# A change to a kernel

A Trainium2 kernel in raw Bass. Each change is traced through the code before it is run; then its result is given, and at the end why.

## The inputs

From the reference program:

~~~python
D_MODEL = 1024
BATCH = 1
SEQ = 1024
DEPTH = 1
D_FF = 2816
RMS_EPS = 1e-6
SUBLN_EPS = 1e-5
CONV_WIDTH = 4
DN_HEADS = 8
DN_HEAD_DIM = 64
DN_WIDTH = DN_HEADS * DN_HEAD_DIM
DN_CHUNK = 64
DIFF_HEADS = 4
DIFF_HEAD_DIM = 64
DIFF_V_DIM = 2 * DIFF_HEAD_DIM
DIFF_QK_WIDTH = DIFF_HEADS * 2 * DIFF_HEAD_DIM
DIFF_V_WIDTH = DIFF_HEADS * DIFF_V_DIM
Q_BLOCK = 128
N_BRANCHES = 2
IN_SPLIT_SIZES = (3 * DN_WIDTH, DN_WIDTH, DN_HEADS, DN_HEADS, DIFF_QK_WIDTH, DIFF_QK_WIDTH, DIFF_V_WIDTH, N_BRANCHES * D_MODEL)
W_IN_COLS = sum(IN_SPLIT_SIZES)
kernel_name = "hybrid_gdn_diffattn_macaron"
~~~

The reference program's inputs, by name, type and shape:

~~~text
x: float32 [1, 1024, 1024]
ffn1_norm: float32 [1, 1024]
ffn1_w_gate: float32 [1, 1024, 2816]
ffn1_w_up: float32 [1, 1024, 2816]
ffn1_w_down: float32 [1, 2816, 1024]
mix_norm: float32 [1, 1024]
w_in: float32 [1, 1024, 5648]
conv_qkv: float32 [1, 4, 1536]
dn_a_log: float32 [1, 8]
dn_dt_bias: float32 [1, 8]
dn_out_norm: float32 [1, 64]
diff_lambda_q1: float32 [1, 64]
diff_lambda_k1: float32 [1, 64]
diff_lambda_q2: float32 [1, 64]
diff_lambda_k2: float32 [1, 64]
diff_subln: float32 [1, 128]
w_branch_a: float32 [1, 512, 1024]
w_branch_b: float32 [1, 512, 1024]
w_out: float32 [1, 1024, 1024]
ffn2_norm: float32 [1, 1024]
ffn2_w_gate: float32 [1, 1024, 2816]
ffn2_w_up: float32 [1, 1024, 2816]
ffn2_w_down: float32 [1, 2816, 1024]
final_norm: float32 [1024]
~~~

## The kernel

This version passes the check below. Parts that the changes do not touch are left out, as marked.

~~~python
from contextlib import ExitStack
import concourse.bass as bass
from concourse import mybir
F32 = mybir.dt.float32
F32R = mybir.dt.float32r
ACT = mybir.ActivationFunctionType
ALU = mybir.AluOpType
AX_X = mybir.AxisListType.X
P = 128
D_MODEL = 1024
T = 1024
DC = D_MODEL // P
# ... lines 13 to 17 left out
DN_HEADS = 8
HP = DN_HEADS // 2
DN_W = DN_HEADS * HD
CH = 64
NCH = T // CH
# ... lines 23 to 35 left out
BETA_ROW = 32
class Core:
    def __init__(self, nc, ctx):
        self.nc = nc
        self.ctx = ctx
        self.n = 0
        self.sems = []
    def sb(self, ctx, name, shape, dt=F32):
        self.n += 1
        return ctx.enter_context(self.nc.sbuf_tensor(f"{name}_{self.n}", shape, dt))
# ... lines 46 to 52 left out
    def ps(self, ctx, name, shape):
        self.n += 1
        return ctx.enter_context(self.nc.psum_tensor(f"{name}_{self.n}", shape, F32))
# ... lines 56 to 64 left out
    for h, bank in enumerate(banks):
        pe.matmul(bank, w_hi, x_hi[:, h * HALF:(h + 1) * HALF], start=start, stop=False)
    for h, bank in enumerate(banks):
        pe.matmul(bank, w_hi, x_lo[:, h * HALF:(h + 1) * HALF], start=False, stop=False)
    for h, bank in enumerate(banks):
        last = pe.matmul(bank, w_lo, x_hi[:, h * HALF:(h + 1) * HALF], start=False, stop=stop)
# ... lines 71 to 90 left out
    c.ident2 = c.sb(per, "ident2", [P, CH])
# ... lines 92 to 153 left out
def norm_phase(core, which, out=None):
# ... lines 155 to 165 left out
    with ExitStack() as ctx:
# ... lines 167 to 177 left out
        def _(act):
# ... lines 179 to 185 left out
            if out is None:
                for k in range(DC):
                    act.wait_ge(scaled, k + 1)
                    act.activation(c.n_hi[:, k, :], nrm[:, k % NB, :], ACT.Copy).then_inc(hi_made, 1)
# ... lines 190 to 209 left out
        def _(dve):
# ... lines 211 to 213 left out
            for k in range(DC):
                if k >= NB:
                    dve.wait_ge(lo_made, k - NB + 1)
                dve.scalar_tensor_tensor(out=nrm[:, k % NB, :], in0=c.xT[:, k, :], scalar=gain[:, k:k + 1],
                                         in1=rstd[:], op0=ALU.mult, op1=ALU.mult).then_inc(scaled, 1)
                if out is None and k >= 1:
                    dve.wait_ge(hi_made, k)
                    dve.tensor_tensor(c.n_lo[:, k - 1, :], nrm[:, (k - 1) % NB, :], c.n_hi[:, k - 1, :].bitcast(F32),
                                      ALU.subtract).then_inc(lo_made, 1)
            if out is None:
                dve.wait_ge(hi_made, DC)
                dve.tensor_tensor(c.n_lo[:, DC - 1, :], nrm[:, (DC - 1) % NB, :],
                                  c.n_hi[:, DC - 1, :].bitcast(F32), ALU.subtract).then_inc(lo_made, 1)
# ... lines 227 to 243 left out
def ffn_phase(core, w_gate, w_up, w_down):
    nc, c = core.nc, core
    PAIRS = FC // 2
    with ExitStack() as ctx:
# ... lines 248 to 270 left out
        def _(sp):
            def load(i, k, src, first=False):
                if not first:
                    sp.wait_ge(ring.lo_made, tile(i, k) - 2)
                sp.dma_start(ring.raw[:, slot(k)], src).then_inc(ring.landed[slot(k)], 16)
# ... lines 276 to 289 left out
        def _(act):
            def hi(i, k, first=False):
# ... lines 292 to 296 left out
                act.activation(ring.hi[:, slot(k)], ring.raw[:, slot(k)], ACT.Copy).then_inc(ring.hi_made, 1)
# ... lines 298 to 302 left out
            def h_split(i, j):
                act.wait_ge(h_made, 2 * i + j + 1)
                act.activation(h_hi[:, j, :], h_raw[:, j, :], ACT.Copy).then_inc(h_hi_made, 1)
# ... lines 306 to 330 left out
        def _(dve):
            def lo(i, k):
                dve.wait_ge(ring.hi_made, tile(i, k) + 1)
                dve.tensor_tensor(ring.lo[:, slot(k)], ring.raw[:, slot(k)], ring.hi[:, slot(k)].bitcast(F32),
                                  ALU.subtract).then_inc(ring.lo_made, 1)
            def gated(i, j):
                dve.wait_ge(silu_done, 2 * i + j + 1)
                dve.wait_ge(product_done, 4 * i + 2 * j + 2)
                dve.tensor_tensor(h_raw[:, j, :], sg[:], ps_u[:].rearrange("p h t -> p (h t)"),
                                  ALU.mult).then_inc(h_made, 1)
            def h_rest(i, j):
                dve.wait_ge(h_hi_made, 2 * i + j + 1)
                dve.tensor_tensor(h_lo[:, j, :], h_raw[:, j, :], h_hi[:, j, :].bitcast(F32),
                                  ALU.subtract).then_inc(h_lo_made, 1)
            def add_down(i):
                for d in range(DC):
                    dve.wait_ge(down_done, DC * i + d + 1)
                    dve.scalar_tensor_tensor(out=c.xT[:, d, :], in0=ps_d[:, d % 2].rearrange("p h t -> p (h t)"),
                                             scalar=0.5, in1=c.xT[:, d, :], op0=ALU.mult,
                                             op1=ALU.add).then_inc(added, 1)
# ... lines 351 to 420 left out
def past(engine, sem, value):
    if not (isinstance(value, int) and value <= 0):
        engine.wait_ge(sem, value)
def wait_apart(engine, sem, value):
    engine.wait_ge(sem, value)
    engine.nop(nofuse=True)
def mixer_setup(core, a):
    nc, c, per = core.nc, core, core.ctx
    c.masks = c.sb(per, "masks", [P, 7, CH])
# ... lines 430 to 436 left out
    with ExitStack() as ctx:
# ... lines 438 to 443 left out
        cut = c.sem("masks_cut")
        step = c.sem("lam_step")
# ... lines 446 to 449 left out
        def _(sp):
            for kind in range(3):
                for hp in range(HP):
                    col = kind * DN_W + hp * P
# ... lines 454 to 469 left out
        def _(pool):
            made = [0]
            def select(view, op, fill, base, pattern, mult):
                pool.wait_ge(cut, made[0])
                pool.affine_select(out=view, in_=view, compare_op=op, fill=fill, base=base, pattern=pattern,
                                   channel_multiplier=mult).then_inc(cut, 1)
                made[0] += 1
            pool.memset(wide[:], 1.0).then_inc(cut, 1)
            pool.memset(c.sel[:], 0.0).then_inc(cut, 1)
# ... lines 479 to 489 left out
            for kind in range(2):
                view = c.sel[BETA_ROW * kind:BETA_ROW * kind + 2 * DN_HEADS].rearrange("r h (b q) -> r h b q", b=2)
                select(view, ALU.not_equal, 1.0, -DN_HEADS * kind, [[-2, HP], [-1, 2], [0, CH]], 1)
        N_CUT = 2 + 18 + 2 + 2
        @block.vector
        def _(dve):
# ... lines 496 to 501 left out
            dve.tensor_scalar(c.branch_gain[:, 1:2], c.branch_gain[:, 1:2], 1.0 - LAM_INIT, None, ALU.mult)
            for m in range(2):
                dve.tensor_tensor(lam_in[:, m, :], lam_in[:, 2 * m, :], lam_in[:, 2 * m + 1, :],
                                  ALU.mult).then_inc(step, 1)
                dve.wait_ge(step, m + 1)
            dve.tensor_reduce(lam_sum[:, 0:2], lam_in[:, 0:2, :], AX_X, ALU.add).then_inc(step, 1)
            dve.wait_ge(exped, 1)
            dve.tensor_tensor(lam_sum[:, 2:3], lam_sum[:, 1:2], lam_sum[:, 0:1], ALU.subtract).then_inc(step, 1)
            dve.wait_ge(step, 4)
            dve.tensor_scalar(lam_sum[:, 3:4], lam_sum[:, 2:3], -LAM_INIT, None, ALU.add).then_inc(step, 1)
            dve.wait_ge(lam_ready, 1)
            dve.tensor_copy(c.neg_lam[:], lam_ps[:, 0:1])
            dve.wait_ge(cut, N_CUT)
            dve.tensor_tensor(c.masks[:], wide[:, :, 0:CH], wide[:, :, CH:P], ALU.add)
            dve.wait_ge(exped, 2)
            dve.tensor_scalar(c.neg_a[:], c.neg_a[:], -1.0, None, ALU.mult)
        @block.scalar
        def _(act):
            act.wait_ge(step, 3)
            act.activation(lam_sum[:, 0:2], lam_sum[:, 0:2], ACT.Exp).then_inc(exped, 1)
            act.wait_ge(loaded, 16 * N_LOADS)
            act.activation(c.neg_a[:], c.neg_a[:], ACT.Exp).then_inc(exped, 1)
        @block.tensor
        def _(pe):
            pe.wait_ge(step, 5)
            pe.matmul(lam_ps[:, 0:1], c.ones[0:1, :], lam_sum[:, 3:4], start=True, stop=True).then_inc(lam_ready, 1)
def column_tiles(w, first, count):
    return w[0, :, first:first + count * P].rearrange("(k p) (f c) -> f p k c", p=P, c=P)
def project(pe, core, ring, slot, banks):
    for d in range(DC):
        last = three_pass(pe, banks, ring.hi[:, slot, d], ring.lo[:, slot, d], core.n_hi[:, d], core.n_lo[:, d],
                          d == 0, d == DC - 1)
    return last
def dn_project_phase(core, a, qkv, gc, beta):
    nc, c = core.nc, core
    with ExitStack() as ctx:
# ... lines 538 to 542 left out
        ps_x = c.ps(ctx, "ps_proj", [P, 3, NH, HALF])
        ps_s = c.ps(ctx, "ps_sum", [P, NH, HALF])
# ... lines 545 to 562 left out
        def _(sp):
            def load(i, kind):
                past(sp, ring.lo_made, 3 * i + kind - 2)
# ... lines 566 to 568 left out
            with sp.Fori(1, HP) as i:
# ... lines 570 to 574 left out
        def _(act):
            def hi(i, kind):
                act.wait_ge(ring.landed[kind], 16 * i + 16)
                past(act, projected, 3 * i + kind - 2)
                act.activation(ring.hi[:, kind], ring.raw[:, kind], ACT.Copy).then_inc(ring.hi_made, 1)
            def root_of(i, kind):
                act.wait_ge(head_summed, 2 * i + kind + 1)
                past(act, normed, 2 * i + kind)
                act.activation(root[:], flat(ps_s[:]), ACT.Sqrt, bias=c.eps[:, 0:1]).then_inc(rooted, 1)
            def pair(i, last=False):
                for kind in range(3):
# ... lines 586 to 588 left out
                    past(act, conv_step, 4 * (3 * i + kind))
                    act.activation(pad[:, CONV - 1:], flat(ps_x[:, kind]), ACT.Copy).then_inc(padded, 1)
# ... lines 591 to 594 left out
                    if kind < 2:
                        past(act, head_summed, 2 * i + kind)
# ... lines 597 to 601 left out
            with act.Fori(1, HP - 1) as i:
                pair(i)
            pair(HP - 1, True)
            R = 2 * DN_HEADS
            ab = flat(ps_x[0:R, 0])
            act.wait_ge(projected, NT + 1)
            act.wait_ge(normed, 2 * HP)
            act.activation(pad[0:R, 0:T], ab, ACT.Identity, bias=c.dt_bias[:]).then_inc(gate_act, 1)
            act.activation(beta, ab, ACT.Sigmoid).then_inc(gate_act, 1)
            act.wait_ge(gate_act, 1)
            act.activation(acc[0:R, :], pad[0:R, 0:T], ACT.Abs).then_inc(gate_act, 1)
            act.wait_ge(gate_act, 3)
            act.activation(sq[0:R, :], acc[0:R, :], ACT.Exp, scale=-1.0).then_inc(gate_act, 1)
            act.wait_ge(gate_act, 4)
            act.activation(root[0:R, :], sq[0:R, :], ACT.Ln, bias=1.0).then_inc(gate_act, 1)
        @block.vector
        def _(dve):
            def lo(i, kind):
                dve.wait_ge(ring.hi_made, 3 * i + kind + 1)
                dve.tensor_tensor(ring.lo[:, kind], ring.raw[:, kind], ring.hi[:, kind].bitcast(F32),
                                  ALU.subtract).then_inc(ring.lo_made, 1)
            def normalise(i, kind):
# ... lines 624 to 628 left out
                dve.scalar_tensor_tensor(out=x, in0=x, scalar=(HD ** -0.5 if kind == 0 else 1.0), in1=root[:],
                                         op0=ALU.mult, op1=ALU.mult).then_inc(normed, 1)
            def pair(i, last=False):
                for kind in range(3):
# ... lines 633 to 637 left out
                    past(dve, silu_done, 3 * i + kind)
                    dve.tensor_scalar(acc[:], pad[:, CONV - 1:], w(CONV - 1), None, ALU.mult).then_inc(conv_step, 1)
                    for tap in range(CONV - 1):
                        dve.wait_ge(conv_step, s0 + tap + 1)
                        dve.scalar_tensor_tensor(out=acc[:], in0=pad[:, tap:tap + T], scalar=w(tap), in1=acc[:],
                                                 op0=ALU.mult, op1=ALU.add).then_inc(conv_step, 1)
# ... lines 644 to 649 left out
            pair(0)
            with dve.Fori(1, HP - 1) as i:
                pair(i)
            pair(HP - 1, True)
            R = 2 * DN_HEADS
            dve.wait_ge(gate_act, 5)
            dve.scalar_tensor_tensor(out=root[0:R, :], in0=pad[0:R, 0:T], scalar=0.0, in1=root[0:R, :], op0=ALU.max,
                                     op1=ALU.add).then_inc(gate_step, 1)
            dve.memset(acc[0:R, :], 1.0).then_inc(gate_step, 1)
            dve.wait_ge(gate_step, 2)
            dve.memset(acc[0:R, :].rearrange("r (n s) -> r n s", s=CH)[:, :, 0:1], 0.0).then_inc(gate_step, 1)
            dve.tensor_scalar(root[0:R, :], root[0:R, :], c.neg_a[:], None, ALU.mult).then_inc(gate_step, 1)
            dve.wait_ge(gate_step, 4)
            dve.tensor_tensor_scan(gc, acc[0:R, :], root[0:R, :], 0.0, ALU.mult, ALU.add)
        @block.tensor
        def _(pe):
            def tile(i, kind):
                pe.wait_ge(ring.lo_made, 3 * i + kind + 1)
                past(pe, padded, 3 * i + kind - 2)
                project(pe, c, ring, kind, [ps_x[:, kind, 0], ps_x[:, kind, 1]]).then_inc(projected, 1)
            def head_sum(i, kind):
                pe.wait_ge(squared, 2 * i + kind + 1)
                past(pe, rooted, 2 * i + kind)
                for h in range(NH):
                    last = pe.matmul(ps_s[:, h], c.head_ones[:], sq[:, h * HALF:(h + 1) * HALF], start=True, stop=True)
                last.then_inc(head_summed, 1)
            def pair(i):
                tile(i, 0)
                tile(i, 1)
                head_sum(i, 0)
                tile(i, 2)
                head_sum(i, 1)
            pair(0)
            with pe.Fori(1, HP) as i:
                pair(i)
            tile(HP, 0)
def dn_phase(core, qkv, gc, beta):
# ... lines 687 to 737 stand in the diff
                for h in range(2):
                    r = slice(h * CH, (h + 1) * CH)
# ... lines 740 to 881 stand in the diff
    with ExitStack() as ctx:
        ring = Ring(c, ctx, 3)
        q, k = c.sb(ctx, "q", [P, T]), c.sb(ctx, "k", [P, T])
        v = c.sb(ctx, "v", [P, NQ, P])
        bias = c.sb(ctx, "bias", [P, T])
        sc = c.sb(ctx, "scores", [P, 2, 2, T])
        pT = c.sb(ctx, "probs_t", [P, NQ, P])
        neg_max = c.sb(ctx, "neg_max", [P, 2, 2])
        total = c.sb(ctx, "total", [P, 2, 2])
        ps_s = c.ps(ctx, "ps_scores", [P, 2, NH, HALF])
        ps_t = c.ps(ctx, "ps_turned", [P, 2, 4, P])
        ps_o = c.ps(ctx, "ps_out", [P, 2, HALF])
        s = {n: c.sem(n) for n in (
            "bias", "projected", "evacuated", "v_turned", "v_made", "scored", "biased", "maxed", "negated",
            "exped", "inverted", "combining", "combined", "turned", "pT_made", "o_ps", "o_made")}
        block = ctx.enter_context(nc.Block())
        kinds = [column_tiles(a["w_in"], off, DF_HEADS) for off in (OFF_Q, OFF_K, OFF_V)]
        flat = lambda x: x.rearrange("p h t -> p (h t)")
        NTB = sum((i // 4) + 1 for i in range(NQ))
        tb0 = [sum((j // 4) + 1 for j in range(i)) for i in range(NQ + 1)]
        @block.sync
        def _(sp):
            def load(h, kind):
                past(sp, ring.lo_made, 3 * h + kind - 2)
                sp.dma_start(ring.raw[:, kind], kinds[kind][h]).then_inc(ring.landed[kind], 16)
            for kind in range(3):
                load(0, kind)
            with sp.Fori(1, DF_HEADS) as h:
                for kind in range(3):
                    load(h, kind)
        @block.gpsimd
        def _(pool):
            pool.iota(bias[:], pattern=[[1, T]], base=-(T - P), channel_multiplier=-1,
                      allow_small_or_imprecise_dtypes=True).then_inc(s["bias"], 1)
            pool.wait_ge(s["bias"], 1)
            pool.affine_select(out=bias[:], in_=bias[:], compare_op=ALU.is_ge, fill=NEG, base=T - P,
                               pattern=[[-1, T]], channel_multiplier=1).then_inc(s["bias"], 1)
        @block.tensor
        def _(pe):
            def head(h):
                for kind in range(3):
                    pe.wait_ge(ring.lo_made, 3 * h + kind + 1)
                    if kind < 2:
                        past(pe, s["biased"], 2 * NQ * h)
# ... lines 926 to 929 left out
                past(pe, s["pT_made"], NTB * h)
                for g in range(2):
                    for j in range(4):
                        kb = 4 * g + j
                        last = pe.transpose(ps_t[:, g, j], sc[:, 0, 0, kb * P:(kb + 1) * P], c.ident[:])
                    last.then_inc(s["v_turned"], 1)
                def scores(i):
# ... lines 937 to 945 left out
                    last.then_inc(s["scored"], 1)
                scores(0)
                pe.wait_ge(s["v_made"], 2 * h + 2)
                for i in range(NQ):
# ... lines 950 to 952 left out
                    for g in range(i // 4 + 1):
# ... lines 954 to 956 left out
                        for j in range(min(4, i + 1 - 4 * g)):
                            kb = 4 * g + j
                            last = pe.transpose(ps_t[:, g, j], sc[:, i % 2, 0, kb * P:(kb + 1) * P], c.ident[:])
                        last.then_inc(s["turned"], 1)
                    pe.wait_ge(s["pT_made"], NTB * h + tb0[i + 1])
                    past(pe, s["o_made"], NQ * h + i - 1)
                    for kb in range(i + 1):
                        last = pe.matmul(ps_o[:, i % 2, 0:P], v[:, kb], pT[:, kb], start=(kb == 0), stop=(kb == i))
                    last.then_inc(s["o_ps"], 1)
            head(0)
            with pe.Fori(1, DF_HEADS) as h:
                head(h)
        @block.scalar
        def _(act):
            def hi(h, kind):
                act.wait_ge(ring.landed[kind], 16 * h + 16)
                past(act, s["projected"], 3 * h + kind - 2)
                act.activation(ring.hi[:, kind], ring.raw[:, kind], ACT.Copy).then_inc(ring.hi_made, 1)
            def head(h, last=False):
                hi(h, 2)
                for kind, dst, scale in ((0, q[:], HD ** -0.5), (1, k[:], 1.0), (2, sc[:, 0, 0, :], 1.0)):
                    act.wait_ge(s["projected"], 3 * h + kind + 1)
                    if kind == 0:
                        past(act, s["o_ps"], NQ * h)
                    act.activation(dst, flat(ps_s[:, kind % 2]), ACT.Copy, scale=scale).then_inc(s["evacuated"], 1)
# ... lines 982 to 984 left out
                def exps(i):
                    act.wait_ge(s["negated"], NQ * h + i + 1)
                    for m in range(2):
                        act.activation(sc[:, i % 2, m, 0:(i + 1) * P], sc[:, i % 2, m, 0:(i + 1) * P], ACT.Exp,
                                       bias=neg_max[:, i % 2, m:m + 1],
                                       accum_out=total[:, i % 2, m:m + 1]).then_inc(s["exped"], 1)
                def take_turned(i):
                    for g in range(i // 4 + 1):
                        w = min(4, i + 1 - 4 * g)
                        act.wait_ge(s["turned"], NTB * h + tb0[i] + g + 1)
                        past(act, s["o_ps"], NQ * h + i)
                        act.activation(pT[:, 4 * g:4 * g + w], ps_t[:, g, 0:w], ACT.Copy).then_inc(s["pT_made"], 1)
                def take_out(i):
                    wait_apart(act, s["o_ps"], NQ * h + i + 1)
                    act.activation(obT[:, h, i * P:(i + 1) * P], ps_o[:, i % 2, 0:P], ACT.Copy).then_inc(s["o_made"], 1)
# ... lines 1000 to 1010 left out
            with act.Fori(1, DF_HEADS - 1) as h:
# ... lines 1012 to 1014 left out
        def _(dve):
            def lo(h, kind):
                dve.wait_ge(ring.hi_made, 3 * h + kind + 1)
                dve.tensor_tensor(ring.lo[:, kind], ring.raw[:, kind], ring.hi[:, kind].bitcast(F32),
                                  ALU.subtract).then_inc(ring.lo_made, 1)
            def head(h, last=False):
# ... lines 1021 to 1027 left out
                def bias_and_max(i):
                    n = (i + 1) * P
                    dve.wait_ge(s["scored"], NQ * h + i + 1)
                    if i >= 2:
                        dve.wait_ge(s["turned"], NTB * h + tb0[i - 1])
                    for m in range(2):
                        dve.scalar_tensor_tensor(out=sc[:, i % 2, m, 0:n], in0=bias[:, T - n:T],
                                                 scalar=c.slopes[:, bass.ts(h, 1)],
                                                 in1=flat(ps_s[:, m])[:, 0:n], op0=ALU.mult,
                                                 op1=ALU.add).then_inc(s["biased"], 1)
                    dve.wait_ge(s["biased"], 2 * NQ * h + 2 * i + 2)
                    dve.tensor_reduce(neg_max[:, i % 2], sc[:, i % 2, :, 0:n], AX_X, ALU.max).then_inc(s["maxed"], 1)
                    dve.wait_ge(s["maxed"], NQ * h + i + 1)
                    dve.tensor_scalar(neg_max[:, i % 2], neg_max[:, i % 2], -1.0, None, ALU.mult).then_inc(s["negated"], 1)
                def combine(i):
# ... lines 1043 to 1047 left out
                    dve.tensor_scalar(w[:, 1:2], w[:, 1:2], c.neg_lam[:], None, ALU.mult).then_inc(s["combining"], 1)
                    dve.wait_ge(s["combining"], 3 * (NQ * h + i) + 2)
                    dve.tensor_scalar(sc[:, i % 2, 1, 0:n], sc[:, i % 2, 1, 0:n], w[:, 1:2], None,
                                      ALU.mult).then_inc(s["combining"], 1)
                    dve.wait_ge(s["combining"], 3 * (NQ * h + i) + 3)
                    dve.scalar_tensor_tensor(out=sc[:, i % 2, 0, 0:n], in0=sc[:, i % 2, 0, 0:n], scalar=w[:, 0:1],
                                             in1=sc[:, i % 2, 1, 0:n], op0=ALU.mult,
                                             op1=ALU.add).then_inc(s["combined"], 1)
# ... lines 1056 to 1063 left out
            with dve.Fori(0, DF_HEADS - 1) as h:
                head(h)
            head(DF_HEADS - 1, True)
def branch_norm_phase(core, a, raw, lo_parts, hi_parts):
    nc, c = core.nc, core
    with ExitStack() as ctx:
# ... lines 1070 to 1074 left out
        ps_z = c.ps(ctx, "ps_z", [P, NH, HALF])
        ps_s = c.ps(ctx, "ps_sum", [P, NH, HALF])
# ... lines 1077 to 1100 left out
        def _(act):
            def hi(t):
                act.wait_ge(ring.landed[t % 2], 16 * (t // 2) + 16)
                past(act, s["z_ps"], t - 1)
                act.activation(ring.hi[:, t % 2], ring.raw[:, t % 2], ACT.Copy).then_inc(ring.hi_made, 1)
            hi(0)
            hi(1)
            for t in range(HP):
                for b in range(2):
# ... lines 1110 to 1123 left out
                    act.activation(hi_parts[b][:, t, :], val[:], ACT.Copy).then_inc(s["hi"], 1)
        @block.vector
        def _(dve):
            def lo(t):
                dve.wait_ge(ring.hi_made, t + 1)
                dve.tensor_tensor(ring.lo[:, t % 2], ring.raw[:, t % 2], ring.hi[:, t % 2].bitcast(F32),
                                  ALU.subtract).then_inc(ring.lo_made, 1)
# ... lines 1131 to 1133 left out
            for t in range(HP):
                for b in range(2):
# ... lines 1136 to 1142 left out
                    ins = dve.scalar_tensor_tensor(out=out, in0=raw[b][:, t, :], scalar=c.branch_gain[:, b:b + 1],
                                                   in1=root[:], op0=ALU.mult, op1=ALU.mult)
                    if b == 0:
                        ins.then_inc(s["dve"], 1)
# ... lines 1147 to 1149 left out
                        ins = dve.tensor_tensor(out, out, gate[:], ALU.mult)
                    ins.then_inc(s["value"], 1)
                    dve.wait_ge(s["hi"], j + 1)
                    dve.tensor_tensor(lo_parts[b][:, t, :], val[:], hi_parts[b][:, t, :].bitcast(F32),
                                      ALU.subtract).then_inc(s["lo"], 1)
                    if b == 0 and t + 2 < HP:
                        lo(t + 2)
def merge_phase(core, a, o_hi, o_lo):
    nc, c = core.nc, core
    with ExitStack() as ctx:
# ... lines 1160 to 1186 left out
        def _(sp):
            def load(d, kind, src):
# ... lines 1189 to 1193 left out
                else:
                    sp.dma_start(ring.raw[:, slot], src).then_inc(ring.landed[slot], 16)
# ... lines 1196 to 1206 left out
        def _(act):
            def split(slot, landed):
                act.wait_ge(ring.landed[slot], landed)
                act.activation(ring.hi[:, slot], ring.raw[:, slot], ACT.Copy).then_inc(ring.hi_made, 1)
# ... lines 1211 to 1222 left out
            def gate(d, b, dst):
                act.wait_ge(s["gates"], 2 * d + b + 1)
                past(act, s["m_lo"], d)
                act.activation(dst[:], flat(ps_g[:]), ACT.Sigmoid).then_inc(s["sig"], 1)
            def merged(d):
                act.wait_ge(s["mul"], 3 * d + 3)
                past(act, s["out_ps"], NO * d)
                act.activation(m_hi[:], ga[:], ACT.Copy).then_inc(s["m_hi"], 1)
# ... lines 1231 to 1238 left out
            def chunk(d, last=False):
                hi(d, GA)
                hi(d, GB)
                gate(d, 0, ga)
                if not last:
                    hi(d + 1, BR)
                else:
                    split(1, 48 * DC - 16)
                gate(d, 1, gb)
                if not last:
                    hi(d + 1, OUT)
                merged(d)
# ... lines 1251 to 1254 left out
        def _(dve):
            def lo(t, slot):
                dve.wait_ge(ring.hi_made, t + 1)
                dve.tensor_tensor(ring.lo[:, slot], ring.raw[:, slot], ring.hi[:, slot].bitcast(F32),
                                  ALU.subtract).then_inc(ring.lo_made, 1)
            def gated(d, b, dst):
                dve.wait_ge(s["sig"], 2 * d + b + 1)
                dve.tensor_tensor(dst[:], dst[:], flat(ps_y[:, b]), ALU.mult).then_inc(s["mul"], 1)
            def merged(d):
                dve.wait_ge(s["mul"], 3 * d + 2)
                dve.tensor_tensor(ga[:], ga[:], gb[:], ALU.add).then_inc(s["mul"], 1)
            def merged_lo(d):
                dve.wait_ge(s["m_hi"], d + 1)
                dve.tensor_tensor(m_lo[:], ga[:], m_hi[:].bitcast(F32), ALU.subtract).then_inc(s["m_lo"], 1)
            def add_out(d):
                for e in range(DC):
                    for h in range(NH):
                        dve.wait_ge(s["out_ps"], NO * d + NH * e + h + 1)
                        x = c.xT[:, e, h * HALF:(h + 1) * HALF]
                        dve.tensor_tensor(x, x, ps_d[:, h], ALU.add).then_inc(s["added"], 1)
# ... lines 1275 to 1283 left out
            def chunk(d, last=False):
                lo(4 * d + 1, 1)
                add_out(d - 1)
                lo(4 * d + 2, 0)
                gated(d, 0, ga)
                lo(4 * d + 3, 1)
                gated(d, 1, gb)
                merged(d)
                if not last:
                    lo(4 * d + 4, 0)
                merged_lo(d)
# ... lines 1295 to 1339 left out
def mixer(core, a):
    nc, c = core.nc, core
    with ExitStack() as ctx:
        SH = [P, HP, T]
        q_hi, qT = c.sb_shared(ctx, "oa", SH)
        with ExitStack() as dn:
            kT, vT = c.sb(dn, "kT", SH), c.sb(dn, "vT", SH)
            gc_beta = c.sb(dn, "gc_beta", [BETA_ROW + 2 * DN_HEADS, T])
            gc, beta = gc_beta[0:2 * DN_HEADS, :], gc_beta[BETA_ROW:, :]
# ... lines 1349 to 1362 left out
        core = Core(nc, ctx)
# ... lines 1364 to 1399 left out
~~~

## The check

Each version is built for the chip and then run in the instruction-level simulator with its race detector on. The run must end, and the outputs must be finite and agree with the reference within bounds. A version can fail by a data race, a semaphore race, a deadlock, NaN or inf, wrong values, a read of memory that it has not written, or a refusal by the build. The simulator fills memory that was never written with NaN and refuses most reads of bytes that still belong to an earlier tile. The race detector takes semaphore waits and drains, with what follows from them, as order. Queue order serves between TensorE's matmuls and transposes, except in the row-tile case below; on another engine it does not order a compute instruction's write after an earlier compute instruction's read, whatever the distance. It also counts as data races, when nothing orders them, two engines on one PSUM bank and 32-partition quadrant, reads included; two matmuls from different row tiles of one tiling mode into one bank and quadrant; and two Pool instructions in which different Q7 cores both read or both write the same 16 partitions, the cores being counted from each operand's start partition. A wait on an engine's compute instruction covers its earlier compute instructions. Most reads of SBUF or PSUM bytes last written under another tensor's name are refused, padding included.

## Change 1, to the kernel above

~~~diff
--- before.py
+++ after.py
@@ -687,51 +687,55 @@
     nc, c = core.nc, core
     qT, kT, vT = qkv
     R = 2 * DN_HEADS
-    SM = [P, HP, CH]
+    C2 = 2
+    UN = C2 * HP
+    STEPS = NCH // C2
+    SM = [P, UN, CH]
     with ExitStack() as ctx:
         sb = lambda name, shape=SM: c.sb(ctx, name, shape)
         kc, qc, vc = sb("kc"), sb("qc"), sb("vc")
-        rows = sb("gc_beta_chunk", [BETA_ROW + R, CH])
+        rows = sb("gc_beta_chunk", [BETA_ROW + R, C2 * CH])
         gcc, bcc = rows[0:R, :], rows[BETA_ROW:, :]
-        diag = sb("diag", [P, 2 * HP, CH])
-        col = sb("col", [P, 2 * HP])
-        expo = sb("expo", [P, 3, HP])
-        kb, rel, egb, at, attT, qd = sb("kb"), sb("rel"), sb("egb"), sb("at"), sb("attT"), sb("qd")
-        lev = sb("lev", [P, 6, HP, CH])
+        diag = sb("diag", [P, 2, UN, CH])
+        col = sb("col", [P, 2, UN])
+        expo = sb("expo", [P, 3, UN])
+        kb, rel, at, attT = sb("kb"), sb("rel"), sb("at"), sb("attT")
+        qd = sb("qd")
+        lev = sb("lev", [P, 6, UN, CH])
         U, W, M = sb("U"), sb("W"), sb("M")
-        bsc, kbe, kd, vb = sb("bsc", [P, HP]), sb("kbe"), sb("kd"), sb("vb")
-        wtn, vnew, o_nat, S = sb("wtn"), sb("vnew"), sb("o_nat"), sb("S")
-        psA = c.ps(ctx, "ps_bcast", [P, 2, HP, CH])
-        psB = c.ps(ctx, "ps_nat", [P, 2, HP, CH])
-        psC = c.ps(ctx, "ps_att", [P, 2, HP, CH])
-        psD = c.ps(ctx, "ps_W", [P, 2, HP, CH])
-        psE = c.ps(ctx, "ps_M", [P, 2, HP, CH])
-        psF = c.ps(ctx, "ps_F", [P, 2, HP, CH])
-        psG = c.ps(ctx, "ps_G", [P, 2, HP, CH])
-        psH = c.ps(ctx, "ps_oT", [P, 2, HP, CH])
+        bsc, kbe, kd, vb = sb("bsc", [P, UN]), sb("kbe"), sb("kd"), sb("vb")
+        wtn = sb("wtn")
+        vnew, o_nat = sb("vnew", [P, HP, CH]), sb("o_nat")
+        S = sb("state", [P, 2, HP, CH])
+        psA, psB, psC, psD, psE, psF, psG, psH = (
+            c.ps(ctx, f"ps_{n}", SM) for n in ("gc", "k_nat", "v_nat", "att", "M", "beta", "step", "oT"))
         s = {n: c.sem(n) for n in (
             "cut", "bcast", "nat", "kb_made", "scored", "decayed", "small_exp", "U_made", "lev_made",
             "W_ps", "W_made", "M_ps", "M_made", "step_ps", "step_taken", "dve", "wt_ps", "wt_made", "kbe_made",
-            "vnew_ps", "vnew_made", "o_ps", "o_made", "dS_ps", "S_made", "oT_ps", "oT_made", "q_made")}
+            "vnew_ps", "vnew_made", "o_ps", "o_made", "dS_ps", "S_faded", "S_made", "oT_ps", "oT_made", "q_made")}
         block = ctx.enter_context(nc.Block())
         bc = lambda x: x.unsqueeze(2).broadcast_to([P, x.shape[1], CH])
-        over = lambda m: m.unsqueeze(1).broadcast_to([P, HP, CH])
+        over = lambda m: m.unsqueeze(1).broadcast_to([P, UN, CH])
+        pair_of = lambda x, m: x[:, :, bass.ts(m, C2 * CH)].rearrange("p h (c s) -> p c h s", c=C2)
+        units = lambda x: x[:].rearrange("p (c h) s -> p c h s", c=C2)
+        of_chunk = lambda x, i: x[:, i * HP:(i + 1) * HP]
         DV_DIAG, DV_COL, DV_REL = 1, 2, 7
         DV = 14
         LV = 5
         @block.gpsimd
         def _(pool):
-            def chunk(n):
-                past(pool, s["oT_ps"], n)
-                sl = bass.ts(n, CH)
-                for i, (dst, src) in enumerate(((gcc, gc[:, sl]), (bcc, beta[:, sl]), (kc[:], kT[:, :, sl]),
-                                                (qc[:], qT[:, :, sl]), (vc[:], vT[:, :, sl]))):
+            def step(m):
+                past(pool, s["scored"], m)
+                past(pool, s["q_made"], m)
+                sl = bass.ts(m, C2 * CH)
+                for i, (dst, src) in enumerate(((gcc, gc[:, sl]), (bcc, beta[:, sl]), (units(kc), pair_of(kT, m)),
+                                                (units(qc), pair_of(qT, m)), (units(vc), pair_of(vT, m)))):
                     if i < 3:
-                        past(pool, s["cut"], 5 * n + i)
+                        past(pool, s["cut"], 5 * m + i)
                     pool.tensor_copy(dst, src).then_inc(s["cut"], 1)
-            chunk(0)
-            with pool.Fori(1, NCH) as n:
-                chunk(n)
+            step(0)
+            with pool.Fori(1, STEPS) as m:
+                step(m)
         @block.tensor
         def _(pe):
             def stacked(out, lhs, rhs, start=True, stop=True):
@@ -740,142 +744,163 @@
                     last = pe.matmul(out[r], lhs[r], rhs[r], start=start, stop=stop)
                 return last
             def each(out, lhs, rhs):
-                for hp in range(HP):
-                    last = stacked(out[:, hp], lhs[:, hp], rhs if rhs is c.ident2 else rhs[:, hp])
+                for u in range(out.shape[1]):
+                    last = stacked(out[:, u], lhs[:, u], rhs if rhs is c.ident2 else rhs[:, u])
                 return last
-            def chunk(n):
-                first = isinstance(n, int) and n == 0
-                pe.wait_ge(s["cut"], 5 * n + 2)
-                past(pe, s["S_made"], 2 * n + 1 if not first else 0)
+            def step(m):
+                pe.wait_ge(s["cut"], 5 * m + 2)
+                past(pe, s["S_made"], C2 * m + 1 if not isinstance(m, int) else 0)
                 for kind, row in ((0, gcc), (1, bcc)):
                     pick = c.sel[BETA_ROW * kind:BETA_ROW * kind + R]
-                    for hp in range(HP):
-                        last = pe.matmul((psA[:, 0], psF[:, 1])[kind][:, hp], pick[:, hp], row, start=True, stop=True)
+                    for u in range(UN):
+                        i = u // HP
+                        last = pe.matmul((psA, psF)[kind][:, u], pick[:, u % HP], row[:, i * CH:(i + 1) * CH],
+                                         start=True, stop=True)
                 last.then_inc(s["bcast"], 1)
-                wait_apart(pe, s["cut"], 5 * n + 5)
-                each(psB[:, 0], kc, c.ident2)
-                each(psB[:, 1], vc, c.ident2).then_inc(s["nat"], 1)
-                each(psC[:, 0], kc, qc)
-                wait_apart(pe, s["kb_made"], n + 1)
-                each(psC[:, 1], kc, kb).then_inc(s["scored"], 1)
-                wait_apart(pe, s["U_made"], n + 1)
-                each(psD[:, 0], U, c.ident2).then_inc(s["W_ps"], 1)
-                pe.wait_ge(s["W_made"], n + 1)
-                wait_apart(pe, s["lev_made"], n + 1)
+                wait_apart(pe, s["cut"], 5 * m + 5)
+                each(psB, kc, c.ident2)
+                each(psC, vc, c.ident2).then_inc(s["nat"], 1)
+                each(psD, kc, qc)
+                wait_apart(pe, s["kb_made"], m + 1)
+                each(psE, kc, kb).then_inc(s["scored"], 1)
+                pe.wait_ge(s["small_exp"], 2 * m + 2)
+                wait_apart(pe, s["U_made"], m + 1)
+                each(psA, U, c.ident2).then_inc(s["W_ps"], 1)
+                pe.wait_ge(s["W_made"], m + 1)
+                wait_apart(pe, s["lev_made"], m + 1)
                 for lv in range(1, LV + 1):
-                    k = LV * n + lv
+                    k = LV * m + lv
                     if lv > 1:
                         wait_apart(pe, s["step_taken"], k - 1)
-                    each(psE[:, 0], lev[:, lv], W).then_inc(s["M_ps"], 1)
+                    each(psE, lev[:, lv], W).then_inc(s["M_ps"], 1)
                     wait_apart(pe, s["M_made"], k)
-                    last = each(psF[:, 0], M, U)
+                    last = each(psF, M, U)
                     if lv < LV:
-                        last = each(psG[:, 0], U, M)
+                        last = each(psG, U, M)
                     last.then_inc(s["step_ps"], 1)
-                pe.wait_ge(s["step_taken"], LV * n + LV)
-                wait_apart(pe, s["kbe_made"], n + 1)
-                each(psE[:, 0], kbe, U).then_inc(s["wt_ps"], 1)
-                pe.wait_ge(s["wt_made"], n + 1)
-                wait_apart(pe, s["S_made"], 2 * n + 1)
-                for hp in range(HP):
-                    stacked(psG[:, 0, hp], U[:, hp], vb[:, hp], True, False)
-                    last = stacked(psG[:, 0, hp], wtn[:, hp], S[:, hp], False, True)
-                last.then_inc(s["vnew_ps"], 1)
-                pe.wait_ge(s["vnew_made"], n + 1)
-                wait_apart(pe, s["q_made"], n + 1)
-                for hp in range(HP):
-                    stacked(psF[:, 0, hp], qd[:, hp], S[:, hp], True, False)
-                    last = stacked(psF[:, 0, hp], attT[:, hp], vnew[:, hp], False, True)
-                last.then_inc(s["o_ps"], 1)
-                each(psD[:, 0], kd, vnew).then_inc(s["dS_ps"], 1)
-                past(pe, s["oT_made"], n)
-                wait_apart(pe, s["o_made"], n + 1)
-                each(psH[:, 0], o_nat, c.ident2).then_inc(s["oT_ps"], 1)
-            chunk(0)
-            with pe.Fori(1, NCH) as n:
-                chunk(n)
+                pe.wait_ge(s["step_taken"], LV * m + LV)
+                wait_apart(pe, s["kbe_made"], m + 1)
+                each(psE, kbe, U).then_inc(s["wt_ps"], 1)
+                pe.wait_ge(s["wt_made"], m + 1)
+                for i in range(C2):
+                    k = C2 * m + i
+                    wait_apart(pe, s["S_made"], k + 1)
+                    for hp in range(HP):
+                        u = i * HP + hp
+                        stacked(psG[:, u], U[:, u], vb[:, u], True, False)
+                        last = stacked(psG[:, u], wtn[:, u], S[:, i, hp], False, True)
+                    last.then_inc(s["vnew_ps"], 1)
+                    pe.wait_ge(s["q_made"], m + 1)
+                    wait_apart(pe, s["vnew_made"], k + 1)
+                    each(of_chunk(psA, i), of_chunk(kd, i), vnew).then_inc(s["dS_ps"], 1)
+                    for hp in range(HP):
+                        u = i * HP + hp
+                        bank = (psF, psD)[i]
+                        stacked(bank[:, u], qd[:, u], S[:, i, hp], True, False)
+                        last = stacked(bank[:, u], attT[:, u], vnew[:, hp], False, True)
+                    last.then_inc(s["o_ps"], 1)
+                past(pe, s["oT_made"], m)
+                wait_apart(pe, s["o_made"], C2 * m + C2)
+                each(psH, o_nat, c.ident2).then_inc(s["oT_ps"], 1)
+            step(0)
+            with pe.Fori(1, STEPS) as m:
+                step(m)
         @block.scalar
         def _(act):
-            def chunk(n):
-                act.wait_ge(s["dve"], DV * n + DV_REL)
+            def step(m):
+                act.wait_ge(s["dve"], DV * m + DV_REL)
                 act.activation(expo[:], expo[:], ACT.Exp).then_inc(s["small_exp"], 1)
-                act.activation(egb[:], psA[:, 0], ACT.Exp).then_inc(s["small_exp"], 1)
                 act.activation(rel[:], rel[:], ACT.Exp).then_inc(s["decayed"], 1)
-                act.wait_ge(s["W_ps"], n + 1)
-                act.activation(W[:], psD[:, 0], ACT.Copy).then_inc(s["W_made"], 1)
+                act.activation(qd[:], psA[:], ACT.Exp).then_inc(s["small_exp"], 1)
+                act.wait_ge(s["W_ps"], m + 1)
+                act.activation(W[:], psA[:], ACT.Copy).then_inc(s["W_made"], 1)
                 for lv in range(1, LV + 1):
-                    act.wait_ge(s["M_ps"], LV * n + lv)
-                    act.activation(M[:], psE[:, 0], ACT.Copy).then_inc(s["M_made"], 1)
-                act.wait_ge(s["wt_ps"], n + 1)
-                act.activation(wtn[:], psE[:, 0], ACT.Copy, scale=-1.0).then_inc(s["wt_made"], 1)
-                act.wait_ge(s["vnew_ps"], n + 1)
-                act.activation(vnew[:], psG[:, 0], ACT.Copy).then_inc(s["vnew_made"], 1)
-                act.wait_ge(s["o_ps"], n + 1)
-                act.activation(o_nat[:], psF[:, 0], ACT.Copy).then_inc(s["o_made"], 1)
-            chunk(0)
-            with act.Fori(1, NCH) as n:
-                chunk(n)
+                    act.wait_ge(s["M_ps"], LV * m + lv)
+                    act.activation(M[:], psE[:], ACT.Copy).then_inc(s["M_made"], 1)
+                act.wait_ge(s["wt_ps"], m + 1)
+                act.activation(wtn[:], psE[:], ACT.Copy, scale=-1.0).then_inc(s["wt_made"], 1)
+                for i in range(C2):
+                    act.wait_ge(s["vnew_ps"], C2 * m + i + 1)
+                    past(act, s["o_ps"], C2 * m + i)
+                    act.activation(vnew[:], of_chunk(psG, i), ACT.Copy).then_inc(s["vnew_made"], 1)
+                    act.wait_ge(s["o_ps"], C2 * m + i + 1)
+                    act.activation(of_chunk(o_nat, i), of_chunk((psF, psD)[i], i), ACT.Copy).then_inc(s["o_made"], 1)
+            step(0)
+            with act.Fori(1, STEPS) as m:
+                step(m)
         @block.vector
         def _(dve):
-            def chunk(n):
-                k = [0]
-                first = isinstance(n, int) and n == 0
-                def step(ins):
+            def step(m):
+                n = [0]
+                def ordered(ins):
                     ins.then_inc(s["dve"], 1)
-                    k[0] += 1
+                    n[0] += 1
                 def own(count):
-                    dve.wait_ge(s["dve"], DV * n + count)
-                dve.wait_ge(s["bcast"], n + 1)
-                dve.wait_ge(s["cut"], 5 * n + 5)
-                dve.tensor_tensor(diag[:, 0:HP], psA[:, 0], over(c.ident2[:]), ALU.mult)
-                step(dve.tensor_tensor(diag[:, HP:], psF[:, 1], over(c.ident2[:]), ALU.mult))
-                dve.tensor_tensor(kb[:], kc[:], psF[:, 1], ALU.mult).then_inc(s["kb_made"], 1)
+                    dve.wait_ge(s["dve"], DV * m + count)
+                dve.wait_ge(s["bcast"], m + 1)
+                dve.wait_ge(s["cut"], 5 * m + 5)
+                dve.tensor_tensor(diag[:, 0], psA[:], over(c.ident2[:]), ALU.mult)
+                ordered(dve.tensor_tensor(diag[:, 1], psF[:], over(c.ident2[:]), ALU.mult))
+                dve.tensor_tensor(kb[:], kc[:], psF[:], ALU.mult).then_inc(s["kb_made"], 1)
                 own(DV_DIAG)
-                step(dve.tensor_reduce(col[:], diag[:], AX_X, ALU.add))
+                ordered(dve.tensor_reduce(col[:], diag[:], AX_X, ALU.add))
                 own(DV_COL)
-                last_gc = psA[:, 0, :, CH - 1]
-                step(dve.tensor_copy(expo[:, 0, :], col[:, 0:HP]))
-                step(dve.tensor_tensor(expo[:, 1, :], last_gc, col[:, 0:HP], ALU.subtract))
-                step(dve.tensor_copy(expo[:, 2, :], last_gc))
-                step(dve.tensor_tensor(rel[:], psA[:, 0], bc(col[:, 0:HP]), ALU.subtract))
+                last_gc = psA[:, :, CH - 1]
+                ordered(dve.tensor_copy(expo[:, 0, :], col[:, 0]))
+                ordered(dve.tensor_tensor(expo[:, 1, :], last_gc, col[:, 0], ALU.subtract))
+                ordered(dve.tensor_copy(expo[:, 2, :], last_gc))
+                ordered(dve.tensor_tensor(rel[:], psA[:], bc(col[:, 0]), ALU.subtract))
                 own(6)
-                step(dve.tensor_scalar(rel[:], rel[:], 0.0, None, ALU.min))
-                dve.wait_ge(s["small_exp"], 2 * n + 2)
-                step(dve.tensor_tensor(bsc[:], col[:, HP:], expo[:, 0, :], ALU.mult))
-                dve.wait_ge(s["decayed"], n + 1)
-                step(dve.tensor_tensor(rel[:], rel[:], over(c.masks[:, 6]), ALU.mult))
+                ordered(dve.tensor_scalar(rel[:], rel[:], 0.0, None, ALU.min))
+                dve.wait_ge(s["decayed"], m + 1)
+                ordered(dve.tensor_tensor(rel[:], rel[:], over(c.masks[:, 6]), ALU.mult))
+                own(8)
+                dve.wait_ge(s["scored"], m + 1)
+                ordered(dve.tensor_tensor(at[:], psE[:], rel[:], ALU.mult))
                 own(9)
-                dve.wait_ge(s["scored"], n + 1)
-                step(dve.tensor_tensor(at[:], psC[:, 1], rel[:], ALU.mult))
+                ordered(dve.tensor_tensor(lev[:, 0], at[:], over(c.masks[:, 0]), ALU.mult))
                 own(10)
-                step(dve.tensor_tensor(lev[:, 0], at[:], over(c.masks[:, 0]), ALU.mult))
-                own(11)
                 dve.tensor_tensor(U[:], over(c.ident2[:]), lev[:, 0], ALU.subtract).then_inc(s["U_made"], 1)
                 for lv in range(1, LV + 1):
                     last = dve.tensor_tensor(lev[:, lv], at[:], over(c.masks[:, lv]), ALU.mult)
                 last.then_inc(s["lev_made"], 1)
-                step(dve.tensor_tensor(attT[:], psC[:, 0], rel[:], ALU.mult))
-                dve.tensor_tensor(qd[:], qc[:], egb[:], ALU.mult).then_inc(s["q_made"], 1)
-                dve.wait_ge(s["nat"], n + 1)
-                step(dve.tensor_tensor(kd[:], psB[:, 0], bc(expo[:, 1, :]), ALU.mult))
-                step(dve.tensor_tensor(vb[:], psB[:, 1], bc(col[:, HP:]), ALU.mult))
-                dve.tensor_tensor(kbe[:], psB[:, 0], bc(bsc[:]), ALU.mult).then_inc(s["kbe_made"], 1)
+                def rest():
+                    ordered(dve.tensor_tensor(attT[:], psD[:], rel[:], ALU.mult))
+                    dve.wait_ge(s["small_exp"], 2 * m + 2)
+                    ordered(dve.tensor_tensor(bsc[:], col[:, 1], expo[:, 0, :], ALU.mult))
+                    dve.tensor_tensor(qd[:], qc[:], qd[:], ALU.mult).then_inc(s["q_made"], 1)
+                    yield
+                    ordered(dve.tensor_tensor(kd[:], psB[:], bc(expo[:, 1, :]), ALU.mult))
+                    ordered(dve.tensor_tensor(vb[:], psC[:], bc(col[:, 1]), ALU.mult))
+                    yield
+                    own(12)
+                    dve.tensor_tensor(kbe[:], psB[:], bc(bsc[:]), ALU.mult).then_inc(s["kbe_made"], 1)
+                    yield
+                gaps = rest()
                 for lv in range(1, LV + 1):
-                    dve.wait_ge(s["step_ps"], LV * n + lv)
+                    if lv <= 3:
+                        next(gaps)
+                    dve.wait_ge(s["step_ps"], LV * m + lv)
                     if lv < LV:
-                        dve.tensor_tensor(W[:], W[:], psG[:, 0], ALU.subtract)
-                    dve.tensor_tensor(U[:], U[:], psF[:, 0], ALU.subtract).then_inc(s["step_taken"], 1)
-                dve.wait_ge(s["dS_ps"], n + 1)
-                dve.tensor_tensor(S[:], S[:], bc(expo[:, 2, :]), ALU.mult).then_inc(s["S_made"], 1)
-                dve.wait_ge(s["S_made"], 2 * n + 2)
-                dve.tensor_tensor(S[:], S[:], psD[:, 0], ALU.add).then_inc(s["S_made"], 1)
-                dve.wait_ge(s["oT_ps"], n + 1)
-                dve.tensor_copy(qT[:, :, bass.ts(n, CH)], psH[:, 0]).then_inc(s["oT_made"], 1)
-                assert k[0] == DV
+                        dve.tensor_tensor(W[:], W[:], psG[:], ALU.subtract)
+                    dve.tensor_tensor(U[:], U[:], psF[:], ALU.subtract).then_inc(s["step_taken"], 1)
+                for i in range(C2):
+                    k = C2 * m + i
+                    fade = bc(expo[:, 2, i * HP:(i + 1) * HP])
+                    after = S[:, 1 - i]
+                    past(dve, s["o_ps"], k)
+                    dve.wait_ge(s["S_made"], k + 1)
+                    dve.tensor_tensor(after, S[:, i], fade, ALU.mult).then_inc(s["S_faded"], 1)
+                    dve.wait_ge(s["S_faded"], k + 1)
+                    dve.wait_ge(s["dS_ps"], k + 1)
+                    dve.tensor_tensor(after, after, of_chunk(psA, i), ALU.add).then_inc(s["S_made"], 1)
+                dve.wait_ge(s["oT_ps"], m + 1)
+                dve.tensor_copy(pair_of(qT, m), units(psH)).then_inc(s["oT_made"], 1)
+                assert n[0] == DV, n
             dve.memset(S[:], 0.0).then_inc(s["S_made"], 1)
-            chunk(0)
-            with dve.Fori(1, NCH) as n:
-                chunk(n)
+            step(0)
+            with dve.Fori(1, STEPS) as m:
+                step(m)
 def attention_phase(core, a, obT):
     nc, c = core.nc, core
     NQ = T // P
~~~

### Trace

1. Hunks in order.
- Shapes: `UN` = 8, `STEPS` = 8, `SM` = [128, 8, 64]. `egb` goes, `S` gets two slots, `vnew` stays at 4 units. `rows` becomes [48, 128]. Six of the eight PSUM tensors are renamed, and semaphore `S_faded` is new.
- Views: `pair_of`, `units`, `of_chunk`; `over` covers 8 units.
- Pool: `oT_ps` wait replaced by `scored` and `q_made`; three copies take 4-D views.
- Tensor: `psA` holds gc, then the U transpose, then dS; `psE` scores, M and wt; `psF`/`psD` outputs; a two-chunk inner loop.
- Scalar: exp of `psA` goes into `qd`; two vnew/out pairs.
- Vector: reordered chain, `rest()` spread over levels 1 to 3, `nat` wait removed, state ping-pong.

2. Space. Each PSUM tensor is 8*64*4 = 2048 B, one bank, so eight fill PSUM, and the old [P, 2, 4, 64] tensors were also 2048 B each. SBUF of this phase: sixteen 2048 B tensors = 32768, `vnew` 1024, `state` 2048, `lev` 12288, `diag` 4096, `rows` 512, `col` 64, `expo` 96, `bsc` 32: 52928 B. The full resident total depends on omitted lines and cannot be formed. The projection phase, with the same kT, vT and gc_beta arguments, has `pad`, `acc`, `sq` and `root` of about 4 KiB each plus a ring used as three slots of 8*128 floats in raw, hi and lo (36864 B), about 53 KB if the omitted allocations match those uses. No space failure is shown.

3. Does `assert n[0] == DV` hold? `ordered` calls: diag 1, col 2, expo 3, 4, 5, rel 6, min 7, mask 8, at 9, lev0 10, attT 11, bsc 12, kd 13, vb 14. `DV` = 14 and `DV_REL` = 7 fit. `own(8)`, `own(9)`, `own(10)` and `own(12)` name mask, at, lev0 and bsc, the producers needed next. `rest()` has three yields and three `next` calls.

4. Operands. `pair_of(kT, m)` has partition plus dims c (step 64), h (step 1024) and s (step 1); `units(kc)` is [128, 2, 4, 64] and steps no partition in a later dim. The Trainium skill gives operands a 4-D tensor layout, and the passing Pool code already uses a three-free-dim pattern in `select`. m = 7 covers columns 896 to 1023. `units(psH)` reads PSUM from Vector only; Pool touches only SBUF. Every Vector `tensor_tensor` has at most one PSUM input. `out.shape[1]` is 8 for a tensor and 4 for `of_chunk(psA, i)`. Legal.

5. Pool running ahead. At m = 1 Pool waits `scored` >= 1 and `q_made` >= 1. The Tensor readers of `kc`, `vc`, `rows` and `qc` all precede `scored`; Vector's `kb` read of `kc` precedes `kb_made`, which Tensor awaits before it. Vector's last read of `qc` carries `q_made`. Among Pool instructions, i = 0, 1 and 2 wait for `cut` 5m, 5m+1, 5m+2, so the copies starting at partition 32 are ordered against the full-width ones; copies 2, 3 and 4 all start at partition 0, with the same core map. Can Pool read `qT` pair 1 while Vector writes pair 0? Columns 128–255 and 0–127 of each head are disjoint bytes. Closed.

6. Bank `psA`. Vector reads it in diag, expo 1, expo 2 and rel. Scalar's read into `qd` follows `act.wait_ge(s["dve"], DV * m + DV_REL)`; value 14m+7 covers all four. Tensor's overwrite follows `small_exp` 2m+2 and `U_made`; the W copy is closed by `W_made`. For m = 0, dS of chunk 0 goes to units 0–3; Vector adds it and raises `S_made` to 2. Tensor's chunk 1 waits `S_made` >= 2 before dS writes units 4–7 in that bank. At m = 1 the broadcast waits `S_made` >= 3, the second add. At m = 7 it waits for 15, equal to memset 1 plus 14 adds. No collision.

7. The other banks.
- `psF`: beta reads end by `kb_made`; the level reads by `step_taken`; Scalar's output read by `o_made` 2m+2, awaited before the next step.
- `psD`: attT precedes `q_made`, which Tensor awaits before the chunk 1 output; Scalar's read ends by `o_made`.
- `psE`: `at` precedes `lev_made`; M copies are closed by `M_made`, wtn by `wt_made`.
- `psG`: level 4's read ends by `step_taken`; vnew reads by `vnew_made`.
- `psH`: `past(pe, s["oT_made"], m)`.
- `psB` and `psC`: Tensor waits `kbe_made`, after kd and vb.

8. Is the missing `nat` wait a race? Vector waited `scored` >= m+1 before `at`. The `psB` and `psC` matmuls are earlier on Tensor, and a wait on an engine's compute instruction covers its earlier compute instructions.

9. Row tiles and bits. `stacked` sends rows 0–63 to output partitions 0–63 and rows 64–127 to 64–127, so the two row tiles use different quadrants. The broadcasts, with 16 rows from partition 0 or 32, write `psA` or `psF` only after the waits in steps 6 and 7. The PSUM page says a start clears bits over a whole bank and quadrants; each two-matmul group finishes its accumulation before the next unit's start, and finished units keep their data.

10. The state. Memset makes `S_made` 1. Chunk k = 0: Vector writes `S[:, 1]` from `S[:, 0]` after `S_made` >= 1; waits `S_faded` 1 and `dS_ps` 1; adds. Chunk 1: `past(dve, s["o_ps"], k)` requires `o_ps` >= 1 before overwriting `S[:, 0]`, which chunk 0's output read; `S_made` >= 2 protects its source. k = 2 waits `o_ps` >= 2 before overwriting `S[:, 1]`; k = 15 waits `o_ps` >= 15. Chunk i uses `S[:, i]` in vnew and output, so the recurrence alternates correctly and returns to slot 0.

11. `qd`, vnew and neighbours. Scalar writes exp into `qd`, Vector waits `small_exp` 2m+2 and multiplies in place, Tensor waits `q_made`. Next step's `qd` write comes after Scalar's own wait on `o_ps` 2m+2. A new `vnew` waits `o_ps` k, covering the earlier dS and output reads. `o_nat` is rewritten only after a later `o_ps`, behind the old oT matmuls. `kd` and `vb` are covered by `kbe_made`. On Vector, the reads of `col`, `diag` and `expo` from step m are behind `own(DV_DIAG)` of step m+1 (count 14m+15); attT, kd and U are rewritten after `oT_ps`. In the levels W and U are updated after `step_ps`, and Tensor's next use waits `step_taken`.

12. Deadlock? Inside a step: cut, bcast, kb_made, scored, decayed path, U_made, W_ps, W_made, lev_made, levels, kbe_made, wt_ps, wt_made, then vnew, dS, o, S_made twice, and oT. `rest()` waits only `small_exp`, whose Scalar source needs dve 7. No wait points at a later item of its own chain. Each semaphore is raised by one engine.

13. Values. Unit u = c*4 + h agrees in `units`, in `u // HP` with `u % HP`, and in `of_chunk`. `last_gc` is each unit's column 63. Sign and order of decay, U levels and state match the old algebra.

14. Nothing found fails. The riskiest access is dS reusing `psA` across chunks; `wait_apart(pe, s["S_made"], k + 1)` and the step-head `S_made` wait close it. The residue is the SBUF total from omitted lines. The forecast is a pass.

Verdict before the run: it passes the check (chance of passing: 88 in 100).

### Result

The version passed the check.

## Why change 1 passed

A near version failed with a data race:

~~~text
PsumBankConflict: PSUM bank conflict (core 0): PE WRITE(ps_gc_139) and the earlier Activation READ(ps_gc_139) both use PSUM bank 0, partitions 0-31, and nothing orders them: the earlier instruction is Activation instruction #207 and engine PE is only synchronized with Activation instructions through #206.
Prior Instruction I-3870 : ACT Activation out=[dt.float32@qd_126_set:[[512, 128], [1, 512]]] in=[dt.float32@ps_gc_139_set:[[512, 128], [1, 512]], 0, 1, 0] func=ActivationFunctionType.Exp  update:S[small_exp_153]++1
[cut]
~~~

From that version to this one:

~~~diff
--- before.py
+++ after.py
@@ -764,4 +764,5 @@
                 wait_apart(pe, s["kb_made"], m + 1)
                 each(psE, kc, kb).then_inc(s["scored"], 1)
+                pe.wait_ge(s["small_exp"], 2 * m + 2)
                 wait_apart(pe, s["U_made"], m + 1)
                 each(psA, U, c.ident2).then_inc(s["W_ps"], 1)
~~~

The most fragile spot is bank `psA`, which `each(psA, U, c.ident2)` overwrites after Scalar's `act.activation(qd[:], psA[:], ACT.Exp)`. The line `pe.wait_ge(s["small_exp"], 2 * m + 2)` keeps it right. Per step, `small_exp` rises twice, first for `expo` and then for the `qd` read, so 2m+2 means that read has completed.

`U_made` alone does not reach that far. Vector makes `U` after waiting for `decayed`, and Scalar issues the `rel` exponential that raises `decayed` before the `qd` read. Vector's own `small_exp` wait stands in `rest()`, after `U_made`.

The near version differs only by lacking this line. Its message names the PE write and the Activation read of `ps_gc`, the instruction updating `small_exp` (#207), and says that PE is synchronized only through #206. #206 is likely the `rel` exponential. The deciding rule, that two engines on one bank and 32-partition quadrant need an order, comes from the check's description and the message. The PSUM page reports such collisions as a hardware error on trn2; neither version was run on a chip.

Later uses of `psA` are held by `W_made`, by `wait_apart(pe, s["S_made"], k + 1)` and by the `S_made` wait at the head of the step.

The trace in hindsight. The forecast was right. Step 6 decided it: "Tensor's overwrite follows `small_exp` 2m+2 and `U_made`" names two waits, and the near version lacked the first.

Step 11 is false for one buffer: "the reads of `col`, `diag` and `expo` from step m are behind `own(DV_DIAG)` of step m+1". `diag` is rewritten before that wait; its earlier read is closed by `own(DV_COL)` of step m, count 14m+2. The statement holds for `col` and `expo`.

Step 12 is inexact in "`rest()` waits only `small_exp`": `rest()` also waits at `own(12)`, on Vector's own `dve`. The earlier `bsc` instruction raises that count, so no deadlock follows.

Step 14 named dS in `psA` as the riskiest access; the near run points to the earlier U transpose in the same bank. Step 2 left the space total open because of omitted lines; the pass settles that the version builds.

To carry over. When a change gives a PSUM bank a second use, check that the writer's waits reach the last reader on each other engine: a semaphore derived from an earlier instruction on that engine does not cover a read issued after it.
